# A change to a kernel

A Trainium2 kernel in Tile. Each change is traced through the code before it is run; then its result is given, and at the end why.

## The inputs

From the reference program:

~~~python
D_MODEL = 1024
BATCH = 1
SEQ = 256
DEPTH = 2
GRID_W = 64
CTX_LEN = 256
EPS = 1e-6
MIX_W = D_MODEL
S5_W = D_MODEL // 4
S5_GROUP = 16
S5_GROUPS = S5_W // S5_GROUP
S5_STATE = 64
MLA_V = 64
MLA_W = D_MODEL // 2
MLA_HEADS = MLA_W // MLA_V
MLA_NOPE = 64
MLA_ROPE = 32
MLA_Q_RANK = 384
MLA_KV_RANK = 256
MLA_SCALE = 1.0 / math.sqrt(MLA_NOPE + MLA_ROPE)
ROPE_BASE = 10000.0
Q_BLOCK = 128
HY_W = D_MODEL // 4
HY_ORDER = 2
HY_POS_EMB = 33
HY_FILTER_W = 64
HY_MIN_DECAY = math.log(1e-2) / 1.5
HY_MAX_DECAY = math.log(1e-2) / 0.3
P_IN = S5_W + MLA_Q_RANK + MLA_KV_RANK + MLA_ROPE + 3 * HY_W
MOE_GROUPS = 4
MOE_PER_GROUP = 8
MOE_EXPERTS = MOE_GROUPS * MOE_PER_GROUP
MOE_TOP_K = 2
MOE_HIDDEN = 512
MOE_BLOCK = 256
kernel_name = 'hybrid_s5_mla_hyena_hmoe_diffusion'
~~~

The reference program's inputs, by name, type and shape:

~~~text
x: float32 [1, 256, 1024]
c: float32 [1, 1024]
ctx: float32 [1, 256, 1024]
c_ctx: float32 [1024]
ada_w: float32 [2, 1024, 6144]
ada_b: float32 [2, 6144]
norm1_g: float32 [2, 1024]
norm2_g: float32 [2, 1024]
w_in: float32 [2, 1024, 1696]
s5_lambda_re: float32 [2, 2, 16, 64]
s5_lambda_im: float32 [2, 2, 16, 64]
s5_log_dt: float32 [2, 2, 16]
s5_b_re: float32 [2, 2, 16, 64, 16]
s5_b_im: float32 [2, 2, 16, 64, 16]
s5_c_re: float32 [2, 2, 16, 16, 64]
s5_c_im: float32 [2, 2, 16, 16, 64]
s5_d: float32 [2, 256]
s5_glu_w: float32 [2, 256, 256]
mla_q_norm_g: float32 [2, 384]
mla_kv_norm_g: float32 [2, 256]
mla_w_uq: float32 [2, 384, 768]
mla_w_ukv: float32 [2, 256, 1024]
hy_short_w: float32 [2, 3, 768]
hy_short_b: float32 [2, 768]
hy_f_w1: float32 [2, 33, 64]
hy_f_b1: float32 [2, 64]
hy_f_w2: float32 [2, 64, 64]
hy_f_b2: float32 [2, 64]
hy_f_w3: float32 [2, 64, 1024]
hy_f_b3: float32 [2, 1024]
hy_f_freq: float32 [2, 2, 64]
hy_bias: float32 [2, 2, 256]
mix_norm_g: float32 [2, 1024]
w_out: float32 [2, 1024, 1024]
moe_w_group: float32 [2, 1024, 4]
moe_w_expert: float32 [2, 1024, 32]
moe_w1: float32 [2, 32, 1024, 512]
moe_w3: float32 [2, 32, 1024, 512]
moe_w2: float32 [2, 32, 512, 1024]
final_g: float32 [1024]
~~~

## The kernel

This version passes the check below. Parts that the changes do not touch are left out, as marked.

~~~python
import math
from contextlib import ExitStack
import numpy as np
import concourse.bass as bass
import concourse.tile as tile
from concourse import mybir
F32 = mybir.dt.float32
F32R = mybir.dt.float32r
BF = mybir.dt.bfloat16
I32 = mybir.dt.int32
AF = mybir.ActivationFunctionType
OP = mybir.AluOpType
AX = mybir.AxisListType
D = 1024
NT = 512
NS = 256
KD = 8
EPS = 1e-6
HEADS = 8
SCALE = 1.0 / math.sqrt(96.0)
NE = 32
CAP = 64
MAGIC = 12582912.0
INV2PI = 1.0 / (2.0 * math.pi)
C1 = 6.28125
C2 = 2.0 * math.pi - 6.28125
PI_CLIP = 3.1415925
BIG = 1.0e30
CP_ADAB, CP_N1, CP_N2, CP_QG, CP_KVG, CP_MIX, CP_SW, CP_SB, CP_D = 0, 48, 56, 64, 67, 69, 77, 95, 101
CP_W = 105
def seg(s):
    return slice(s * NS, (s + 1) * NS)
def build(tc, A, dbg=None):
    nc = tc.nc
    dbg = dbg or {}
    ctx = ExitStack()
    cpool = ctx.enter_context(tc.tile_pool(name="cpool", bufs=1))
    wpool = ctx.enter_context(tc.tile_pool(name="wpool", bufs=5))
    ps = ctx.enter_context(tc.tile_pool(name="ps", bufs=8, space=bass.MemoryType.PSUM))
    cnt = [0]
    def uid(n):
        cnt[0] += 1
        return f"{n}_{cnt[0]}"
    def dump(name, ap):
        if name in dbg:
            nc.sync.dma_start(dbg[name], ap)
    def cons(shape, dt=F32, tag=None):
        t = uid(tag or "c")
        return cpool.tile(shape, dt, name=t, tag=t)
    def bank(p=128, n=512, dt=F32):
        return ps.tile([p, n], dt, name=uid("b"), tag="ps")
    def wpage():
        return wpool.tile([128, 1024], F32, name=uid("w"), tag="st")
    def load(src, p=128, pool=None):
        t = pool.tile([128, 1024], F32, name=uid("w"), tag="mw", bufs=15) if pool else wpage()
        n = 1
        for s in src.shape[1:]:
            n *= s
        flat = src
        if len(src.shape) == 3:
            flat = src.rearrange("p a b -> p (a b)")
        nc.sync.dma_start(t[:p, :n], flat)
        return t
    def act(out, in_, f, **kw):
        nc.scalar.activation(out, in_, f, **kw)
    ident = cons([128, 128], tag="ident")
    nc.sync.dma_start(ident, A["ident"])
    sel = cons([128, 2], tag="sel")
    nc.sync.dma_start(sel, A["sel"])
    xT = cons([128, KD, NT], tag="xT")
    nc.sync.dma_start(xT, A["xT"])
    cT = cons([128, KD, 2], tag="cT")
    nc.sync.dma_start(cT, A["cT"])
    ones = cons([128, 128], tag="ones")
    nc.vector.memset(ones, 1.0)
    epsT = cons([128, 1], tag="eps")
    nc.vector.memset(epsT, EPS)
    hpi = cons([128, 1], tag="hpi")
    nc.vector.memset(hpi, math.pi / 2)
    cact = cons([128, KD, 32], tag="cact")
    nc.vector.memset(cact, 0.0)
    act(cact[:, :, 0:2], cT, AF.Silu)
    iotaN = cons([128, NT], tag="iotaN")
    nc.gpsimd.iota(iotaN, pattern=[[1, NT]], base=0, channel_multiplier=0, allow_small_or_imprecise_dtypes=True)
    triu = cons([128, 128], BF, tag="triu")
    trf = cons([128, 128], tag="trf")
    nc.sync.dma_start(trf, A["triu"])
    nc.vector.tensor_copy(triu, trf)
    onesb = cons([128, 128], BF, tag="onesb")
    nc.vector.memset(onesb, 1.0)
    desc = cons([128, 8], tag="desc")
    nc.sync.dma_start(desc, A["desc"])
    tokid = cons([128, 4], tag="tokid")
    nc.sync.dma_start(tokid, A["tokid"])
    chps, mods, A1s, A2s = [], [], [], []
    for i in range(2):
        chp = cons([128, CP_W], tag="chp")
        nc.sync.dma_start(chp, A["chpack"][i])
        chps.append(chp)
        mods.append(cons([128, 48, 2], tag="mod"))
        A1s.append(cons([128, KD, 2], tag="A1"))
        A2s.append(cons([128, KD, 2], tag="A2"))
    def ada_part(i, part):
        b = [bank(), bank()]
        for k in range(KD):
            w = load(A["adaw"][i, part, k])
            q = k % 4
            for h in range(2):
                nc.tensor.matmul(b[h][32 * q:32 * q + 32, :], cact[:, k, :], w[:, h * 512:(h + 1) * 512],
                                 start=(k < 4), stop=(k >= 4), tile_position=(0, 32 * q))
        s = cpool.tile([128, 2, 512], F32, name=uid("adas"), tag="adas")
        act(s[:, 0], b[0], AF.Copy)
        nc.vector.tensor_copy(s[:, 1], b[1])
        o = bank()
        for c in range(KD):
            nc.tensor.matmul(o[:, 2 * c:2 * c + 2], s[:, c // 4, (c % 4) * 128:(c % 4 + 1) * 128], sel,
                             start=True, stop=True)
        m = mods[i][:, part * 8:part * 8 + 8, :]
        nc.vector.tensor_add(m, o[:, 0:16].rearrange("p (a b) -> p a b", b=2),
                             chps[i][:, CP_ADAB + part * 8:CP_ADAB + part * 8 + 8, None].to_broadcast([128, 8, 2]))
        if part in (1, 4):
            t = (A1s if part == 1 else A2s)[i]
            g = chps[i][:, (CP_N1 if part == 1 else CP_N2):][:, 0:8, None].to_broadcast([128, 8, 2])
            nc.vector.scalar_tensor_tensor(t, m, 1.0, g, op0=OP.add, op1=OP.mult)
    def rstd_of(pool, tiles, nch, n=NT):
        b = bank(n=n)
        for j, t in enumerate(tiles):
            sq = pool(512)[:, 0:n]
            act(sq, t, AF.Square)
            nc.tensor.matmul(b, ones, sq, start=(j == 0), stop=(j == len(tiles) - 1))
        r = pool(512)[:, 0:n]
        act(r, b, AF.Sqrt, scale=1.0 / nch, bias=epsT)
        nc.vector.reciprocal(r, r)
        return r
    def modulate(pool, dst, rstd, As, shift, s0):
        for k in range(KD):
            modulate_k(dst[k], k, rstd, As, shift, s0)
    def modulate_k(dst, k, rstd, As, shift, s0):
        o = s0 * NS
        for s in range(s0, 2):
            d = dst[:, s * NS - o:(s + 1) * NS - o]
            nc.vector.scalar_tensor_tensor(d, xT[:, k, seg(s)], As[:, k, s:s + 1],
                                           rstd[:, s * NS - o:(s + 1) * NS - o], op0=OP.mult, op1=OP.mult)
            act(d, d, AF.Identity, bias=shift[:, k, s:s + 1])
    def sin_reduced(pool, x, shape):
        k = pool.tile(shape, F32, name=uid("rk"), tag="rk", bufs=2)
        nc.vector.tensor_scalar(k, x, INV2PI, MAGIC, op0=OP.mult, op1=OP.add)
        nc.vector.tensor_scalar(k, k, MAGIC, None, op0=OP.subtract)
        nc.vector.scalar_tensor_tensor(x, k, -C1, x, op0=OP.mult, op1=OP.add)
        nc.vector.scalar_tensor_tensor(x, k, -C2, x, op0=OP.mult, op1=OP.add)
        nc.vector.tensor_scalar(x, x, PI_CLIP, -PI_CLIP, op0=OP.min, op1=OP.max)
    def mixer(i):
        chp, mod, A1, A2 = chps[i], mods[i], A1s[i], A2s[i]
        s0 = i
        mctx = ExitStack()
        mx = mctx.enter_context(tc.tile_pool(name=f"mx{i}", bufs=23))
        sm = mctx.enter_context(tc.tile_pool(name=f"sm{i}", bufs=1))
        def page(n=1024):
            if n <= 512:
                return mx.tile([128, n], F32, name=uid("hp"), tag="hp", bufs=23)
            return mx.tile([128, n], F32, name=uid("pg"), tag="pg")
        def small(shape, tag=None, dt=F32, bufs=1):
            t = tag or uid("s")
            return sm.tile(shape, dt, name=uid("s"), tag=t, bufs=bufs)
        sp = wpool.tile([128, 1024], F32, name=uid("s5b"), tag="st")
        nc.sync.dma_start(sp, A["s5bc"][i])
        br, bi, cr, ci = (sp[:, j * 256:(j + 1) * 256].rearrange("p (g h) -> p g h", h=16) for j in range(4))
        lam = small([128, 3, 16])
        nc.sync.dma_start(lam, A["s5lam"][i])
        lre, lim, ldt = lam[:, 0], lam[:, 1], lam[:, 2]
        dt = small([128, 16])
        act(dt, ldt, AF.Exp)
        ang = small([128, 16])
        mag = small([128, 16])
        nc.vector.tensor_mul(mag, lre, dt)
        nc.vector.tensor_mul(ang, lim, dt)
# ... lines 177 to 183 left out
        P = small([128, 2, 9, 16])
# ... lines 185 to 187 left out
        nc.vector.tensor_mul(P[:, 1, 1], mag, sn)
        q = small([128, 6, 16])
        nc.vector.tensor_mul(q[:, 0], lre, lre)
        nc.vector.tensor_mul(q[:, 1], lim, lim)
        nc.vector.tensor_add(q[:, 0], q[:, 0], q[:, 1])
        nc.vector.reciprocal(q[:, 0], q[:, 0])
        nc.vector.tensor_scalar(q[:, 1], P[:, 0, 1], -1.0, None, op0=OP.add)
        nc.vector.tensor_mul(q[:, 2], q[:, 1], lre)
        nc.vector.tensor_mul(q[:, 3], P[:, 1, 1], lim)
        nc.vector.tensor_add(q[:, 2], q[:, 2], q[:, 3])
        nc.vector.tensor_mul(q[:, 2], q[:, 2], q[:, 0])
        nc.vector.tensor_mul(q[:, 4], P[:, 1, 1], lre)
        nc.vector.tensor_mul(q[:, 5], q[:, 1], lim)
        nc.vector.tensor_sub(q[:, 4], q[:, 4], q[:, 5])
        nc.vector.tensor_mul(q[:, 4], q[:, 4], q[:, 0])
        qr = q[:, 2, :, None].to_broadcast([128, 16, 16])
        qi = q[:, 4, :, None].to_broadcast([128, 16, 16])
        B = small([128, 2, 16, 16])
        tb = page()
        t1 = tb[:, 0:256].rearrange("p (g h) -> p g h", h=16)
        nc.vector.tensor_mul(B[:, 0], br, qr)
        nc.vector.tensor_mul(t1, bi, qi)
        nc.vector.tensor_sub(B[:, 0], B[:, 0], t1)
        nc.vector.tensor_mul(B[:, 1], bi, qr)
        nc.vector.tensor_mul(t1, br, qi)
        nc.vector.tensor_add(B[:, 1], B[:, 1], t1)
        tp = small([128, 2, 4, 16])
        for n, m in ((1, 1), (2, 2), (4, 4)):
            a_r, a_i = P[:, 0, 1:1 + m], P[:, 1, 1:1 + m]
            b_r = P[:, 0, n:n + 1].to_broadcast([128, m, 16])
            b_i = P[:, 1, n:n + 1].to_broadcast([128, m, 16])
            o_r, o_i = P[:, 0, n + 1:n + 1 + m], P[:, 1, n + 1:n + 1 + m]
            nc.vector.tensor_mul(o_r, a_r, b_r)
# ... lines 221 to 225 left out
        PR = small([128, 2, 9, 16])
# ... lines 227 to 229 left out
        PV = small([128, 2, 8, 16])
        nc.vector.tensor_copy(PV[0:64], P[0:64, :, 7::-1])
        nc.vector.tensor_copy(PV[64:128], P[64:128, :, 0:8])
        L8 = small([128, 2, 2, 16])
        nc.vector.tensor_copy(L8[:, 0, 0], P[:, 0, 8])
        nc.vector.tensor_copy(L8[:, 0, 1], P[:, 0, 8])
        nc.vector.tensor_scalar(L8[:, 1, 0], P[:, 1, 8], -1.0, None, op0=OP.mult)
        nc.vector.tensor_copy(L8[:, 1, 1], P[:, 1, 8])
        R = [[page(), page()], [page(), page()]]
        R0 = small([128, 2, 16, 16])
        V = [[page(), page()], [page(), page()]]
        for hf in range(2):
            gs = slice(hf * 8, hf * 8 + 8)
            def bc(ap, n):
                return ap[:, gs, None, :].to_broadcast([128, 8, n, 16])
            def pw(t, j, n):
                return t[:, j].rearrange("p e g -> p g e")[:, gs, :, None].to_broadcast([128, 8, n, 16])
            def v4(t, n=8):
                return t.rearrange("p (g e h) -> p g e h", g=8, h=16)
            x = page()
            rr, ri = v4(R[0][hf]), v4(R[1][hf])
            prr = PR[:, 0, 1:9].rearrange("p e g -> p g e")[:, gs, :, None].to_broadcast([128, 8, 8, 16])
            pri = PR[:, 1, 1:9].rearrange("p e g -> p g e")[:, gs, :, None].to_broadcast([128, 8, 8, 16])
            nc.vector.tensor_mul(rr, prr, bc(cr, 8))
            nc.gpsimd.tensor_mul(v4(x), pri, bc(ci, 8))
            nc.vector.tensor_sub(rr, rr, v4(x))
            x2 = page()
            nc.vector.tensor_mul(ri, pri, bc(cr, 8))
            nc.gpsimd.tensor_mul(v4(x2), prr, bc(ci, 8))
            nc.vector.scalar_tensor_tensor(R[1][hf], R[1][hf], -1.0, x2, op0=OP.mult, op1=OP.subtract)
            vr, vi = v4(V[0][hf]), v4(V[1][hf])
            x3 = page()
            nc.vector.tensor_mul(vr, pw(PV, 0, 8), bc(B[:, 0], 8))
            nc.gpsimd.tensor_mul(v4(x3), pw(PV, 1, 8), bc(B[:, 1], 8))
            nc.vector.tensor_sub(vr, vr, v4(x3))
            x4 = page()
            nc.vector.tensor_mul(vi, pw(PV, 0, 8), bc(B[:, 1], 8))
            nc.gpsimd.tensor_mul(v4(x4), pw(PV, 1, 8), bc(B[:, 0], 8))
            nc.vector.tensor_add(vi, vi, v4(x4))
        nc.vector.tensor_copy(R0[:, 0], cr)
        nc.vector.tensor_scalar(R0[:, 1], ci, -1.0, None, op0=OP.mult)
        KT = page()
        KTv = KT[:, 0:960].rearrange("p (g d h) -> p g d h", g=4, h=16)
        kps = [bank(), bank(), bank(), bank()]
        BM = [[page(), page()], [page(), page()]]
        for d in range(2):
            for ri in range(2):
                m = BM[d][ri].rearrange("p (g h) -> p g h", g=16)[:, :, 0:32]
                nc.gpsimd.memset(BM[d][ri], 0.0)
                hp = slice(64 * d, 64 * d + 64)
                nc.vector.tensor_copy(BM[d][ri][hp, 0:512].rearrange("p (g h) -> p g h", g=16)[:, :, 0:16],
                                      B[hp, ri])
        for g in range(16):
            qd, g4 = g % 4, g // 4
            for d in range(2):
                b = kps[d * 2 + g4 // 2]
                o = (g4 % 2) * 144
                for ri in range(2):
                    lhs = BM[d][ri][:, g * 32:g * 32 + 32]
                    rows = slice(32 * qd, 32 * qd + 32)
                    nc.tensor.matmul(b[rows, o:o + 16], lhs, R0[:, ri, g], start=(ri == 0), stop=(ri == 1),
                                     tile_position=(0, 32 * qd))
                for ri in range(2):
                    lhs = BM[d][ri][:, g * 32:g * 32 + 32]
                    nc.tensor.matmul(b[rows, o + 16:o + 144], lhs, R[ri][g // 8][:, (g % 8) * 128:(g % 8) * 128 + 128],
                                     start=(ri == 0), stop=(ri == 1), tile_position=(0, 32 * qd))
        eye = small([128, 16])
        nc.sync.dma_start(eye, A["eye16"])
        dg = small([128, 4, 16])
        nc.vector.tensor_mul(dg, eye[:, None, :].to_broadcast([128, 4, 16]),
                             chp[:, CP_D:CP_D + 4, None].to_broadcast([128, 4, 16]))
        for x in range(2):
            f = kps[x][:, 0:288].rearrange("p (g e h) -> p g e h", g=2, h=16)
            bb = kps[2 + x][:, 0:288].rearrange("p (g e h) -> p g e h", g=2, h=16)
            kk = KTv[:, 2 * x:2 * x + 2]
            act(kk[:, :, 0:7], bb[:, :, 2:9], AF.Copy)
            act(kk[:, :, 8:15], f[:, :, 1:8], AF.Copy)
            nc.vector.tensor_add(kk[:, :, 7], f[:, :, 0], dg[:, 2 * x:2 * x + 2])
            nc.vector.tensor_add(kk[:, :, 7], kk[:, :, 7], bb[:, :, 0])
        nc.gpsimd.dma_start(A["kscr"][i], KT[:, 0:960])
        W = [page(), page()]
        for tau in range(8):
            for hf in range(2):
                src = A["kscr"][i].rearrange("(q h) (g d) -> h g q d", h=32, g=4)[
                    0:16, 2 * hf:2 * hf + 2, :, (7 - tau) * 16:(7 - tau) * 16 + 128]
                for g2 in range(2):
                    nc.gpsimd.dma_start(
                        W[hf][tau * 16:tau * 16 + 16, g2 * 512:g2 * 512 + 512].rearrange("p (q d) -> p q d", q=4),
                        src[:, g2])
        fz = page()
        nc.sync.dma_start(fz[0:33, 0:256], A["zT"])
        nc.sync.dma_start(fz[0:33, 256:320], A["fw1"][i])
        nc.sync.dma_start(fz[0:64, 320:388], A["fw2"][i])
        fw3 = load(A["fw3"][i], 65)
        dec = page(512)
        nc.sync.dma_start(dec, A["decay"].rearrange("p a b -> p (a b)"))
        Fm = page()
        nc.sync.dma_start(Fm, A["F"].rearrange("p a b -> p (a b)"))
        IF = page()
        nc.sync.dma_start(IF, A["IF"].rearrange("p a b -> p (a b)"))
        hyb = small([1, 512])
        nc.sync.dma_start(hyb, A["hyb"][i])
        w2b, b1, b2, f1, f2 = fz[0:64, 320:384], fz[0:64, 384:385], fz[0:64, 385:386], fz[0:64, 386:387], fz[0:64, 387:388]
        hA = page()
        hp = bank(64, 256)
        nc.tensor.matmul(hp, fz[0:33, 256:320], fz[0:33, 0:256], start=True, stop=True)
        h1 = hA[0:64, 0:256]
        nc.vector.tensor_scalar(h1, hp, b1, f1, op0=OP.add, op1=OP.mult)
        sin_reduced(sm, h1, [64, 256])
        act(h1, h1, AF.Sin)
        hp = bank(64, 256)
        nc.tensor.matmul(hp, w2b, h1, start=True, stop=True)
        h2 = hA[0:64, 256:512]
        nc.vector.tensor_scalar(h2, hp, b2, f2, op0=OP.add, op1=OP.mult)
        sin_reduced(sm, h2, [64, 256])
        nc.vector.memset(hA[64:65, 256:512], 1.0)
# ... lines 346 to 363 left out
        for r in range(2):
# ... lines 365 to 372 left out
            for t in range(2):
                nc.tensor.matmul(b, Fm[:, t * 512 + 256 + r * 128:t * 512 + 256 + (r + 1) * 128],
                                 dk[:, t * 512:(t + 1) * 512], start=(t == 0), stop=(t == 1))
            act(Kim[:, r * 512:(r + 1) * 512], b, AF.Copy)
        b = bank()
        for t in range(2):
            nc.tensor.matmul(b[0:1, :], Fm[:, t * 512 + 256:t * 512 + 257], sk[:, t * 512:(t + 1) * 512],
                             start=(t == 0), stop=(t == 1))
        nc.vector.memset(Kim[0:1, 0:512], 0.0)
        nc.vector.tensor_copy(KreB[0:1, :], b[0:1, :])
        rstd = rstd_of(page, [xT[:, k, :] for k in range(KD)], D)
        ada_part(i, 0)
        ada_part(i, 1)
        hT = []
        for k in range(KD // 2):
            t = page()
            hT += [t[:, 0:512], t[:, 512:1024]]
        modulate(sm, hT, rstd, A1, mod[:, 0:8, :], 0)
        if f"h{i}" in dbg:
# ... lines 392 to 394 left out
        def project(m, c0=0):
            w = load(A["win"][i, m])
            b = bank(n=NT - c0)
            for k in range(KD):
                nc.tensor.matmul(b, w[:, k * 128:(k + 1) * 128], hT[k][:, c0:], start=(k == 0), stop=(k == KD - 1))
            return b
# ... lines 401 to 417 left out
        U = page()
        for g4 in range(2):
# ... lines 420 to 422 left out
            (nc.vector.tensor_copy if g4 else nc.scalar.copy)(U[:, g4 * 512:(g4 + 1) * 512], b)
        def Ug(g):
            return U[:, (g % 8) * 128 + (g // 8) * 64:(g % 8) * 128 + (g // 8) * 64 + 64]
        Dr = [page(), page()]
        def Dv(s):
            return Dr[s // 32][:, (s % 32) * 32:(s % 32) * 32 + 32].rearrange("p (r g) -> p r g", r=2)
        for ri in range(2):
# ... lines 430 to 447 left out
        S = [page(), page()]
        def Sv(s):
            return S[s // 32][:, (s % 32) * 32:(s % 32) * 32 + 32].rearrange("p (r g) -> p r g", r=2)
        nc.vector.memset(Sv(0), 0.0)
        for s in range(63):
            a1 = sm.tile([128, 2, 16], F32, name=uid("sa"), tag="sa", bufs=2)
            a2 = sm.tile([128, 2, 16], F32, name=uid("sb"), tag="sb", bufs=2)
# ... lines 455 to 459 left out
        for s in range(s0, 2):
            sv = S[s].rearrange("p (c r g) -> p r g c", r=2, g=16)
            for ri in range(2):
                dst = Sc[ri].rearrange("p (g s c) -> p g s c", g=16, s=2)[:, :, s]
                act(dst[0:64], sv[0:64, ri], AF.Copy)
                nc.vector.tensor_copy(dst[64:128], sv[64:128, ri, :, ::-1])
        nch = nq // 8
        o0 = s0 * 32
        Yt = page()
        Ytv = Yt.rearrange("p (t g h) -> p g t h", t=8, g=8)
        for g4 in range(2):
            b = bank()
            for g in range(4):
                for m in range(2):
                    gg = m * 8 + g4 * 4 + g
                    o = b[nch * m:nch * m + nch, g * 128:(g + 1) * 128]
                    for n, (lhs, rhs) in enumerate(((Ug(gg)[:, o0:], W[gg // 8][:, (gg % 8) * 128:(gg % 8 + 1) * 128]),
                                                    (Sc[0][:, gg * 64 + o0:gg * 64 + 64], R[0][gg // 8][:, (gg % 8) * 128:(gg % 8 + 1) * 128]),
                                                    (Sc[1][:, gg * 64 + o0:gg * 64 + 64], R[1][gg // 8][:, (gg % 8) * 128:(gg % 8 + 1) * 128]))):
                        nc.tensor.matmul(o, lhs, rhs, start=(n == 0), stop=(n == 2), tile_position=(0, nch * m))
            rw = slice(0, 2 * nch)
            (nc.vector.tensor_copy if g4 else nc.scalar.copy)(
                Ytv[rw, g4 * 4:g4 * 4 + 4], b[rw].rearrange("p (g t h) -> p g t h", g=4, t=8))
        ys = page()
        ysv = ys[:, 0:2 * nq].rearrange("p (m c t) -> p m t c", m=2, t=8)
        for t4 in range(2):
            b = bank()
            for t in range(4):
                nc.tensor.transpose(b[:, t * 2 * nch:(t + 1) * 2 * nch],
                                    Yt[0:2 * nch, (t4 * 4 + t) * 128:(t4 * 4 + t + 1) * 128],
                                    ident[0:2 * nch, 0:2 * nch])
            bv = b[:, 0:8 * nch].rearrange("p (t m c) -> p t m c", t=4, m=2)
            for m in range(2):
# ... lines 493 to 591 left out
        for hp in range(HEADS // 2):
            ob = bank(n=nq)
            for hh in range(2):
                h = hp * 2 + hh
                st = sm.tile([128, 4, 4], F32, name=uid("st"), tag="st", bufs=2)
# ... lines 597 to 620 left out
                PT = page()
# ... lines 622 to 628 left out
                if s0 == 0:
                    PC = page(512)
# ... lines 631 to 650 left out
        nsg = 2 - s0
        def tokmajor(src):
            out = []
            for t in range(2):
                b = bank(n=nq)
                for s in range(nsg):
                    for m in range(2):
                        nc.tensor.transpose(b[:, s * 256 + m * 128:s * 256 + (m + 1) * 128],
                                            src[m][:, s * NS + t * 128:s * NS + (t + 1) * 128], ident)
                o = page(512)[:, 0:nq]
                (nc.vector.tensor_copy if t else nc.scalar.copy)(o, b)
                out.append(o)
            return out
        cur = tokmajor(hz[0:2])
        x1 = tokmajor(hz[2:4])
        yhy = []
        for o_ in range(2):
            X = []
            for m in range(4):
                b = bank(n=nq)
                for t in range(2):
                    nc.tensor.matmul(b, Fm[:, t * 512 + m * 128:t * 512 + (m + 1) * 128], cur[t], start=(t == 0), stop=(t == 1))
                X.append(b)
            Yf = []
            for r in range(2):
                ko = slice(r * 512 + o_ * 256, r * 512 + o_ * 256 + 256)
                def kb(t, sl=ko):
                    return t[:, None, sl].to_broadcast([128, nsg, 256])
                krB = kb(KreB, slice(o_ * 256, o_ * 256 + 256)) if r == 0 else kb(Kre)
                def sv(t):
                    return t.rearrange("p (s c) -> p s c", c=256)
# ... lines 682 to 699 left out
            else:
                for m in range(2):
                    b = bank(n=nq)
                    for s in range(nsg):
                        for k in range(4):
                            nc.tensor.matmul(b[:, s * NS:(s + 1) * NS], Yf[k][:, s * 256 + m * 128:s * 256 + (m + 1) * 128],
                                             IF[:, k * 256:(k + 1) * 256], start=(k == 0), stop=(k == 3))
                    nc.vector.tensor_mul(hz[4 + m], hz[4 + m], b)
                    yhy.append(hz[4 + m])
# ... lines 709 to 711 left out
        Y = []
        for tl, n in ((ytl, 256), (ymla, 512), (yhy, 256)):
            r = rstd_of(page, tl, n, nq)
            for t in tl:
                j = len(Y)
                nc.vector.scalar_tensor_tensor(t, t, chp[:, CP_MIX + j:CP_MIX + j + 1], r, op0=OP.mult, op1=OP.mult)
                Y.append(t)
        ada_part(i, 2)
        for m in range(KD):
            w = load(A["wout"][i, m])
            b = bank(n=nq)
            for k in range(KD):
                nc.tensor.matmul(b, w[:, k * 128:(k + 1) * 128], Y[k], start=(k == 0), stop=(k == KD - 1))
            for s in range(s0, 2):
                nc.vector.scalar_tensor_tensor(xT[:, m, seg(s)], b[:, s * NS - cq0:(s + 1) * NS - cq0],
                                               mod[:, 16 + m, s:s + 1], xT[:, m, seg(s)], op0=OP.mult, op1=OP.add)
        if f"xm{i}" in dbg:
            nc.sync.dma_start(dbg[f"xm{i}"], xT)
        return mctx
    def moe(i):
        chp, mod, A2 = chps[i], mods[i], A2s[i]
        s0 = i
        c0 = s0 * NS
        n = NT - c0
        nt = n // 128
        mctx = ExitStack()
        mo = mctx.enter_context(tc.tile_pool(name=f"mo{i}", bufs=1))
        pctx = ExitStack()
        pr = pctx.enter_context(tc.tile_pool(name=f"mr{i}", bufs=1))
        def half(k=512):
            return pr.tile([128, k], F32, name=uid("hf"), tag="hf", bufs=6)
        def keep(shape, dt=F32):
            t = uid("k")
            return mo.tile(shape, dt, name=t, tag=t)
        ada_part(i, 3)
        ada_part(i, 4)
        rstd = rstd_of(half, [xT[:, k, c0:] for k in range(KD)], D, n)
        rw = pr.tile([128, KD, 36], F32, name=uid("rw"), tag="rw")
        nc.sync.dma_start(rw, A["router"][i])
        hH = keep([128, nt, D], F32R)
        hL = keep([128, nt, D], F32R)
        lg = bank(36, n)
        for k in range(KD):
            t = half()[:, 0:n]
            modulate_k(t, k, rstd, A2, mod[:, 24:32, :], s0)
            nc.tensor.matmul(lg, rw[:, k, :], t, start=(k == 0), stop=(k == KD - 1))
            b = bank()
            for j in range(nt):
                nc.tensor.transpose(b[:, j * 128:(j + 1) * 128], t[:, j * 128:(j + 1) * 128], ident)
            bv = b[:, 0:n].rearrange("p (t c) -> p t c", c=128)
            hv = hH[:, :, k * 128:(k + 1) * 128]
            act(hv, bv, AF.Copy)
            nc.vector.tensor_sub(hL[:, :, k * 128:(k + 1) * 128], bv, hv.bitcast(F32))
        lgs = pr.tile([36, n], F32, name=uid("lgs"), tag="lgs")
# ... lines 766 to 769 left out
        L = pr.tile([128, nt, 36], F32, name=uid("L"), tag="L")
# ... lines 771 to 773 left out
        def sc(*shape):
            t = uid("r")
            return pr.tile([128, nt] + list(shape), F32, name=t, tag=t)
        def first_max(v, w, onehot, m):
            nc.vector.tensor_reduce(m, v, axis=AX.X, op=OP.max)
            nc.vector.tensor_tensor(onehot, v, m.to_broadcast([128, nt, w]), op=OP.is_equal)
            nc.vector.tensor_mul(onehot, onehot, desc[:, None, 0:w].to_broadcast([128, nt, w]))
            d = sc(1)
            nc.vector.tensor_reduce(d, onehot, axis=AX.X, op=OP.max)
            nc.vector.tensor_tensor(onehot, onehot, d.to_broadcast([128, nt, w]), op=OP.is_equal)
# ... lines 784 to 788 left out
        nc.vector.tensor_reduce(gs, ge, axis=AX.X, op=OP.add)
# ... lines 790 to 799 left out
        g1, g2 = sc(1), sc(1)
        nc.vector.tensor_sub(g2, v2, v1)
        act(g2, g2, AF.Exp)
        nc.vector.tensor_scalar(g1, g2, 1.0, None, op0=OP.add)
# ... lines 804 to 818 left out
        maskb = pr.tile([128, nt, NE], BF, name=uid("mb"), tag="mb")
# ... lines 820 to 826 left out
        nc.vector.scalar_tensor_tensor(pos, b[:, 0:nt * NE].rearrange("p (t e) -> p t e", e=NE), 1.0, maskf,
                                       op0=OP.add, op1=OP.mult)
        nc.vector.tensor_scalar(pos, pos, -1.0, None, op0=OP.add)
        b = bank()
        for t in range(nt):
            nc.tensor.matmul(b[0:1, 0:NE], onesb[:, 0:1], maskb[:, t, :], start=(t == 0), stop=(t == nt - 1))
        counts = keep([1, NE], I32)
        nc.vector.tensor_copy(counts, b[0:1, 0:NE])
        aux = keep([128, nt, NE, 4], F32R)
        nc.vector.memset(aux[:, :, :, 3].bitcast(F32), 0.0)
        nc.vector.tensor_copy(aux[:, :, :, 0], tokid[:, 0:nt, None].to_broadcast([128, nt, NE]))
        nc.vector.tensor_copy(aux[:, :, :, 1], gatef)
        nc.vector.tensor_sub(aux[:, :, :, 2], gatef, aux[:, :, :, 1].bitcast(F32))
        ada_part(i, 5)
        pctx.close()
        if f"pos{i}" in dbg:
            nc.sync.dma_start(dbg[f"pos{i}"], pos)
        def wk(shape, tag, bufs, dt=F32):
            return mo.tile(shape, dt, name=uid(tag), tag=tag, bufs=bufs)
        def expert(X, w13, w2):
            b = bank()
            for k in range(KD):
                for h in range(2):
                    nc.tensor.matmul(b[64 * h:64 * h + 64, :], X[:, k, :], w13[k][:, h * 512:(h + 1) * 512],
                                     start=(k == 0), stop=(k == KD - 1), tile_position=(0, 64 * h))
            h_ = wk([128, 256], "h", 2)
# ... lines 853 to 855 left out
            for j in range(2):
                nc.tensor.transpose(b[:, j * 128:(j + 1) * 128], h_[:, j * 128:(j + 1) * 128], ident)
            hT = wk([128, 2, 128], "hT", 2)
            nc.vector.tensor_copy(hT, b[:, 0:256].rearrange("p (a b) -> p a b", a=2))
# ... lines 860 to 866 left out
        def slot_info(G, ax):
            b = bank()
            for t in range(nt):
                nc.tensor.matmul(b[:, 0:ax.shape[2] * 4], G[t], ax[:, t].rearrange("p e c -> p (e c)"),
                                 start=(t == 0), stop=(t == nt - 1))
            return b
        def residual(b, k):
            for s in range(s0, 2):
                nc.vector.scalar_tensor_tensor(xT[:, k, seg(s)], b[:, s * NS - c0:(s + 1) * NS - c0],
                                               mod[:, 40 + k, s:s + 1], xT[:, k, seg(s)], op0=OP.mult, op1=OP.add)
        for e0 in range(0, NE, 4):
            G = wk([128, nt, 4, CAP], "G", 1, F32R)
# ... lines 879 to 881 left out
            for k2 in range(KD // 2):
                b = bank()
                for kk in range(2):
                    k = k2 * 2 + kk
                    for t in range(nt):
                        for j, hs in enumerate((hH, hL)):
                            nc.tensor.matmul(b[:, kk * 256:(kk + 1) * 256], hs[:, t, k * 128:(k + 1) * 128],
                                             G[:, t].rearrange("p e c -> p (e c)"),
                                             start=(t == 0 and j == 0), stop=(t == nt - 1 and j == 1))
                bv = b.rearrange("p (k e c) -> p k e c", k=2, e=4)
                for e in range(4):
                    (nc.vector.tensor_copy if e % 2 else nc.scalar.copy)(X4[e][:, k2 * 2:k2 * 2 + 2, :], bv[:, :, e])
            Ys, GTs = [], []
            for e in range(e0, e0 + 4):
                r = (e - e0) % 2
                w13 = [load(A["w13"][i, e, k], pool=mo) for k in range(KD)]
                w2 = [load(A["w2"][i, e, k], pool=mo) for k in range(4)]
                if r == 0:
                    bi = slot_info([G[:, t, e - e0:e - e0 + 2, :].rearrange("p e c -> p (e c)") for t in range(nt)],
                                   aux[:, :, e:e + 2, :])
                    idx = wk([128, 1], "idx", 2)
                    nc.vector.tensor_copy(idx, bi[:, 0:1])
                    wt = wk([128, 4], "wt", 2)
# ... lines 905 to 909 left out
                    Y = [wk([128, D], "Y", 4, F32R) for _ in range(2)]
                b = expert(X4[e - e0], w13, w2)
                for h in range(2):
                    rows = slice(64 * h, 64 * h + 64)
# ... lines 914 to 917 left out
                if r == 1:
                    GT = wk([128, n], "GT", 2, F32R)
# ... lines 920 to 923 left out
                with tc.If(v > CAP):
                    off = wk([128, 1], "off", 1)
                    nc.vector.memset(off, 0.0)
                    with tc.For_i(CAP, v, CAP):
# ... lines 928 to 939 left out
                        X = wk([128, KD, CAP], "X", 6)
# ... lines 941 to 969 left out
    with tc.tile_pool(name="fin", bufs=1) as fin:
        r = rstd_of(lambda k: fin.tile([128, k], F32, name=uid("fh"), tag="fh", bufs=4),
                    [xT[:, k, NS:] for k in range(KD)], D, NS)
        fg = fin.tile([128, KD], F32, name="fg", tag="fg")
        nc.sync.dma_start(fg, A["fg"])
        o = fin.tile([128, KD, NS], F32, name="fo", tag="fo")
# ... lines 976 to 979 left out
def prep(inputs):
# ... lines 981 to 983 left out
    def pk(a):
        return a.reshape(a.shape[:-1] + (a.shape[-1] // 128, 128))
# ... lines 986 to 1008 left out
    def ch(a):
        return a.reshape(2, -1, 128).transpose(0, 2, 1)
# ... lines 1011 to 1015 left out
    def dp(a):
        return a.reshape(2, 2, 16, 64, -1).transpose(0, 1, 3, 2, 4).reshape(2, 128, -1)
# ... lines 1018 to 1041 left out
    Fm = np.concatenate([np.cos(ang), -np.sin(ang)], 1)
# ... lines 1043 to 1046 left out
    IF = np.concatenate([wgt * np.cos(ang.T), -wgt * np.sin(ang.T)], 0)
    IF[256] = (-1.0) ** z(256) / 512
    o["IF"] = c(IF.reshape(4, 128, 256).transpose(1, 0, 2).astype(np.float32))
    rows = np.repeat(z(4), 64).astype(np.float32)
    colv = np.tile(z(64), 4).astype(np.float32)
# ... lines 1052 to 1054 left out
    for j in range(32):
        an[j] = (rows if j < 16 else colv) * inv[j % 8]
        sg[j] = -1.0 if j % 16 < 8 else 1.0
    o["rope"] = c(np.stack([np.tile(np.cos(an), (4, 1)), np.tile(sg * np.sin(an), (4, 1))], 1).astype(np.float32))
    t = np.linspace(0.0, 1.0, 256, dtype=np.float32)[:, None]
    fq = np.linspace(1e-4, 15, 16, dtype=np.float32)
    pa = ((2.0 * math.pi * z(256, dtype=np.float32) / 256)[:, None] * fq).astype(np.float32)
    o["zT"] = c(np.concatenate([t, np.cos(pa), -np.sin(pa)], -1).T.astype(np.float32))
    dl = np.abs(np.linspace(math.log(1e-2) / 1.5, math.log(1e-2) / 0.3, 256, dtype=np.float32))
    o["decay"] = c(np.exp(-t * dl).astype(np.float32).reshape(2, 128, 256).transpose(1, 0, 2))
    return o
_KSCR = (2, 128, 960)
def kernel(**inputs):
    import concourse.bacc as bacc
    from concourse.bass_utils import run_bass_kernel_spmd
    nc = bacc.Bacc("TRN2", target_bir_lowering=False, num_devices=1)
    arrays, A = {}, {}
    for name, a in prep(inputs).items():
        arrays["in_" + name] = a
        A[name] = nc.dram_tensor("in_" + name, a.shape, F32, kind="ExternalInput").ap()
    A["out"] = nc.dram_tensor("out_0", (128, KD, NS), F32, kind="ExternalOutput").ap()
    A["kscr"] = nc.dram_tensor("kscr", _KSCR, F32, kind="Internal").ap()
    with tile.TileContext(nc) as tc:
        build(tc, A)
    r = run_bass_kernel_spmd(nc, [arrays], core_ids=[0])
    o = r.results[0]["out_0"]
    return np.ascontiguousarray(o.transpose(2, 1, 0).reshape(1, NS, D))
~~~

## The check

Each version is built for the chip and then run in the instruction-level simulator with its race detector on. The run must end, and the outputs must be finite and agree with the reference within bounds. A version can fail by a data race, a semaphore race, a deadlock, NaN or inf, wrong values, a read of memory that it has not written, or a refusal by the build. The simulator fills memory that was never written with NaN and refuses most reads of bytes that still belong to an earlier tile. Tile gives a tile its slot at its first write; tiles of one tag take their slots in the order in which the code first writes them, while other ready work may be reordered; a deadlock over slots is found when the kernel is built. The race detector takes semaphore waits and drains, with what follows from them, as order. Queue order serves between TensorE's matmuls and transposes, except in the row-tile case below; on another engine it does not order a compute instruction's write after an earlier compute instruction's read, whatever the distance. It also counts as data races, when nothing orders them, two engines on one PSUM bank and 32-partition quadrant, reads included; two matmuls from different row tiles of one tiling mode into one bank and quadrant; and two Pool instructions in which different Q7 cores both read or both write the same 16 partitions, the cores being counted from each operand's start partition. A wait on an engine's compute instruction covers its earlier compute instructions. Most reads of SBUF or PSUM bytes last written under another tensor's name are refused, padding included.

## Change 1, to the kernel above

~~~diff
--- before.py
+++ after.py
@@ -26,6 +26,7 @@
 C2 = 2.0 * math.pi - 6.28125
 PI_CLIP = 3.1415925
 BIG = 1.0e30
+NPAGE, NHALF = 20, 20
 CP_ADAB, CP_N1, CP_N2, CP_QG, CP_KVG, CP_MIX, CP_SW, CP_SB, CP_D = 0, 48, 56, 64, 67, 69, 77, 95, 101
 CP_W = 105
 def seg(s):
@@ -35,7 +36,7 @@
     dbg = dbg or {}
     ctx = ExitStack()
     cpool = ctx.enter_context(tc.tile_pool(name="cpool", bufs=1))
-    wpool = ctx.enter_context(tc.tile_pool(name="wpool", bufs=5))
+    wpool = ctx.enter_context(tc.tile_pool(name="wpool", bufs=12))
     ps = ctx.enter_context(tc.tile_pool(name="ps", bufs=8, space=bass.MemoryType.PSUM))
     cnt = [0]
     def uid(n):
@@ -52,7 +53,7 @@
     def wpage():
         return wpool.tile([128, 1024], F32, name=uid("w"), tag="st")
     def load(src, p=128, pool=None):
-        t = pool.tile([128, 1024], F32, name=uid("w"), tag="mw", bufs=15) if pool else wpage()
+        t = pool.tile([128, 1024], F32, name=uid("w"), tag="mw") if pool else wpage()
         n = 1
         for s in src.shape[1:]:
             n *= s
@@ -83,9 +84,9 @@
     iotaN = cons([128, NT], tag="iotaN")
     nc.gpsimd.iota(iotaN, pattern=[[1, NT]], base=0, channel_multiplier=0, allow_small_or_imprecise_dtypes=True)
     triu = cons([128, 128], BF, tag="triu")
-    trf = cons([128, 128], tag="trf")
-    nc.sync.dma_start(trf, A["triu"])
-    nc.vector.tensor_copy(triu, trf)
+    trf = wpage()
+    nc.sync.dma_start(trf[:, 0:128], A["triu"])
+    nc.vector.tensor_copy(triu, trf[:, 0:128])
     onesb = cons([128, 128], BF, tag="onesb")
     nc.vector.memset(onesb, 1.0)
     desc = cons([128, 8], tag="desc")
@@ -100,7 +101,7 @@
         mods.append(cons([128, 48, 2], tag="mod"))
         A1s.append(cons([128, KD, 2], tag="A1"))
         A2s.append(cons([128, KD, 2], tag="A2"))
-    def ada_part(i, part):
+    def ada_part(i, part, tmp):
         b = [bank(), bank()]
         for k in range(KD):
             w = load(A["adaw"][i, part, k])
@@ -108,26 +109,30 @@
             for h in range(2):
                 nc.tensor.matmul(b[h][32 * q:32 * q + 32, :], cact[:, k, :], w[:, h * 512:(h + 1) * 512],
                                  start=(k < 4), stop=(k >= 4), tile_position=(0, 32 * q))
-        s = cpool.tile([128, 2, 512], F32, name=uid("adas"), tag="adas")
-        act(s[:, 0], b[0], AF.Copy)
-        nc.vector.tensor_copy(s[:, 1], b[1])
-        o = bank()
-        for c in range(KD):
-            nc.tensor.matmul(o[:, 2 * c:2 * c + 2], s[:, c // 4, (c % 4) * 128:(c % 4 + 1) * 128], sel,
-                             start=True, stop=True)
         m = mods[i][:, part * 8:part * 8 + 8, :]
-        nc.vector.tensor_add(m, o[:, 0:16].rearrange("p (a b) -> p a b", b=2),
-                             chps[i][:, CP_ADAB + part * 8:CP_ADAB + part * 8 + 8, None].to_broadcast([128, 8, 2]))
+        for h in range(2):
+            s = tmp(512)
+            (nc.vector.tensor_copy if h else nc.scalar.copy)(s, b[h])
+            o = bank()
+            for c in range(4):
+                nc.tensor.transpose(o[:, c * 128:(c + 1) * 128], s[:, c * 128:(c + 1) * 128], ident)
+            ov = o.rearrange("p (c q r) -> p c r q", c=4, q=4)[:, :, 0:2, :]
+            nc.vector.tensor_reduce(m[:, 4 * h:4 * h + 4, :, None], ov, axis=AX.X, op=OP.add)
+        nc.vector.tensor_add(m, m, chps[i][:, CP_ADAB + part * 8:CP_ADAB + part * 8 + 8, None].to_broadcast([128, 8, 2]))
         if part in (1, 4):
             t = (A1s if part == 1 else A2s)[i]
             g = chps[i][:, (CP_N1 if part == 1 else CP_N2):][:, 0:8, None].to_broadcast([128, 8, 2])
             nc.vector.scalar_tensor_tensor(t, m, 1.0, g, op0=OP.add, op1=OP.mult)
     def rstd_of(pool, tiles, nch, n=NT):
-        b = bank(n=n)
-        for j, t in enumerate(tiles):
+        acc = None
+        for t in tiles:
             sq = pool(512)[:, 0:n]
             act(sq, t, AF.Square)
-            nc.tensor.matmul(b, ones, sq, start=(j == 0), stop=(j == len(tiles) - 1))
+            if acc is not None:
+                nc.gpsimd.tensor_add(sq, sq, acc)
+            acc = sq
+        b = bank(n=n)
+        nc.tensor.matmul(b, ones, acc, start=True, stop=True)
         r = pool(512)[:, 0:n]
         act(r, b, AF.Sqrt, scale=1.0 / nch, bias=epsT)
         nc.vector.reciprocal(r, r)
@@ -153,11 +158,11 @@
         chp, mod, A1, A2 = chps[i], mods[i], A1s[i], A2s[i]
         s0 = i
         mctx = ExitStack()
-        mx = mctx.enter_context(tc.tile_pool(name=f"mx{i}", bufs=23))
+        mx = mctx.enter_context(tc.tile_pool(name=f"mx{i}", bufs=NPAGE))
         sm = mctx.enter_context(tc.tile_pool(name=f"sm{i}", bufs=1))
         def page(n=1024):
             if n <= 512:
-                return mx.tile([128, n], F32, name=uid("hp"), tag="hp", bufs=23)
+                return mx.tile([128, n], F32, name=uid("hp"), tag="hp", bufs=NHALF)
             return mx.tile([128, n], F32, name=uid("pg"), tag="pg")
         def small(shape, tag=None, dt=F32, bufs=1):
             t = tag or uid("s")
@@ -202,8 +207,8 @@
         nc.vector.tensor_mul(q[:, 4], q[:, 4], q[:, 0])
         qr = q[:, 2, :, None].to_broadcast([128, 16, 16])
         qi = q[:, 4, :, None].to_broadcast([128, 16, 16])
-        B = small([128, 2, 16, 16])
-        tb = page()
+        B = page(512).rearrange("p (r g h) -> p r g h", r=2, g=16)
+        tb = page(512)
         t1 = tb[:, 0:256].rearrange("p (g h) -> p g h", h=16)
         nc.vector.tensor_mul(B[:, 0], br, qr)
         nc.vector.tensor_mul(t1, bi, qi)
@@ -236,7 +241,7 @@
         nc.vector.tensor_scalar(L8[:, 1, 0], P[:, 1, 8], -1.0, None, op0=OP.mult)
         nc.vector.tensor_copy(L8[:, 1, 1], P[:, 1, 8])
         R = [[page(), page()], [page(), page()]]
-        R0 = small([128, 2, 16, 16])
+        R0 = page(512).rearrange("p (r g h) -> p r g h", r=2, g=16)
         V = [[page(), page()], [page(), page()]]
         for hf in range(2):
             gs = slice(hf * 8, hf * 8 + 8)
@@ -271,10 +276,9 @@
         KT = page()
         KTv = KT[:, 0:960].rearrange("p (g d h) -> p g d h", g=4, h=16)
         kps = [bank(), bank(), bank(), bank()]
-        BM = [[page(), page()], [page(), page()]]
+        BM = [[page(512), page(512)], [page(512), page(512)]]
         for d in range(2):
             for ri in range(2):
-                m = BM[d][ri].rearrange("p (g h) -> p g h", g=16)[:, :, 0:32]
                 nc.gpsimd.memset(BM[d][ri], 0.0)
                 hp = slice(64 * d, 64 * d + 64)
                 nc.vector.tensor_copy(BM[d][ri][hp, 0:512].rearrange("p (g h) -> p g h", g=16)[:, :, 0:16],
@@ -306,16 +310,16 @@
             act(kk[:, :, 8:15], f[:, :, 1:8], AF.Copy)
             nc.vector.tensor_add(kk[:, :, 7], f[:, :, 0], dg[:, 2 * x:2 * x + 2])
             nc.vector.tensor_add(kk[:, :, 7], kk[:, :, 7], bb[:, :, 0])
-        nc.gpsimd.dma_start(A["kscr"][i], KT[:, 0:960])
-        W = [page(), page()]
+        for qd in range(4):
+            nc.gpsimd.dma_start(A["kscr"][i][:, qd], KT[32 * qd:32 * qd + 16, 0:960])
+        W = mx.tile([128, 2048], F32, name=uid("W"), tag="W", bufs=1)
         for tau in range(8):
-            for hf in range(2):
-                src = A["kscr"][i].rearrange("(q h) (g d) -> h g q d", h=32, g=4)[
-                    0:16, 2 * hf:2 * hf + 2, :, (7 - tau) * 16:(7 - tau) * 16 + 128]
-                for g2 in range(2):
-                    nc.gpsimd.dma_start(
-                        W[hf][tau * 16:tau * 16 + 16, g2 * 512:g2 * 512 + 512].rearrange("p (q d) -> p q d", q=4),
-                        src[:, g2])
+            nc.gpsimd.dma_start(W[tau * 16:tau * 16 + 16, :].rearrange("p (g d) -> p g d", g=16),
+                                A["kscr"][i].rearrange("h q (g d) -> h (q g) d", g=4)[
+                                    :, :, (7 - tau) * 16:(7 - tau) * 16 + 128])
+        def Wg(g):
+            j = (g % 4) * 4 + g // 4
+            return W[:, j * 128:(j + 1) * 128]
         fz = page()
         nc.sync.dma_start(fz[0:33, 0:256], A["zT"])
         nc.sync.dma_start(fz[0:33, 256:320], A["fw1"][i])
@@ -325,9 +329,7 @@
         nc.sync.dma_start(dec, A["decay"].rearrange("p a b -> p (a b)"))
         Fm = page()
         nc.sync.dma_start(Fm, A["F"].rearrange("p a b -> p (a b)"))
-        IF = page()
-        nc.sync.dma_start(IF, A["IF"].rearrange("p a b -> p (a b)"))
-        hyb = small([1, 512])
+        hyb = page(512)[0:1, :]
         nc.sync.dma_start(hyb, A["hyb"][i])
         w2b, b1, b2, f1, f2 = fz[0:64, 320:384], fz[0:64, 384:385], fz[0:64, 385:386], fz[0:64, 386:387], fz[0:64, 387:388]
         hA = page()
@@ -381,8 +383,9 @@
         nc.vector.memset(Kim[0:1, 0:512], 0.0)
         nc.vector.tensor_copy(KreB[0:1, :], b[0:1, :])
         rstd = rstd_of(page, [xT[:, k, :] for k in range(KD)], D)
-        ada_part(i, 0)
-        ada_part(i, 1)
+        if i == 0:
+            ada_part(0, 0, page)
+            ada_part(0, 1, page)
         hT = []
         for k in range(KD // 2):
             t = page()
@@ -473,7 +476,7 @@
                 for m in range(2):
                     gg = m * 8 + g4 * 4 + g
                     o = b[nch * m:nch * m + nch, g * 128:(g + 1) * 128]
-                    for n, (lhs, rhs) in enumerate(((Ug(gg)[:, o0:], W[gg // 8][:, (gg % 8) * 128:(gg % 8 + 1) * 128]),
+                    for n, (lhs, rhs) in enumerate(((Ug(gg)[:, o0:], Wg(gg)),
                                                     (Sc[0][:, gg * 64 + o0:gg * 64 + 64], R[0][gg // 8][:, (gg % 8) * 128:(gg % 8 + 1) * 128]),
                                                     (Sc[1][:, gg * 64 + o0:gg * 64 + 64], R[1][gg // 8][:, (gg % 8) * 128:(gg % 8 + 1) * 128]))):
                         nc.tensor.matmul(o, lhs, rhs, start=(n == 0), stop=(n == 2), tile_position=(0, nch * m))
@@ -661,6 +664,10 @@
                 (nc.vector.tensor_copy if t else nc.scalar.copy)(o, b)
                 out.append(o)
             return out
+        Fm = page()
+        nc.sync.dma_start(Fm, A["F"].rearrange("p a b -> p (a b)"))
+        IF = page()
+        nc.sync.dma_start(IF, A["IF"].rearrange("p a b -> p (a b)"))
         cur = tokmajor(hz[0:2])
         x1 = tokmajor(hz[2:4])
         yhy = []
@@ -716,7 +723,7 @@
                 j = len(Y)
                 nc.vector.scalar_tensor_tensor(t, t, chp[:, CP_MIX + j:CP_MIX + j + 1], r, op0=OP.mult, op1=OP.mult)
                 Y.append(t)
-        ada_part(i, 2)
+        ada_part(i, 2, page)
         for m in range(KD):
             w = load(A["wout"][i, m])
             b = bank(n=nq)
@@ -743,8 +750,8 @@
         def keep(shape, dt=F32):
             t = uid("k")
             return mo.tile(shape, dt, name=t, tag=t)
-        ada_part(i, 3)
-        ada_part(i, 4)
+        ada_part(i, 3, half)
+        ada_part(i, 4, half)
         rstd = rstd_of(half, [xT[:, k, c0:] for k in range(KD)], D, n)
         rw = pr.tile([128, KD, 36], F32, name=uid("rw"), tag="rw")
         nc.sync.dma_start(rw, A["router"][i])
@@ -837,8 +844,12 @@
         nc.vector.tensor_copy(aux[:, :, :, 0], tokid[:, 0:nt, None].to_broadcast([128, nt, NE]))
         nc.vector.tensor_copy(aux[:, :, :, 1], gatef)
         nc.vector.tensor_sub(aux[:, :, :, 2], gatef, aux[:, :, :, 1].bitcast(F32))
-        ada_part(i, 5)
+        ada_part(i, 5, half)
+        if i == 0:
+            ada_part(1, 0, half)
+            ada_part(1, 1, half)
         pctx.close()
+        mb = mctx.enter_context(tc.tile_pool(name=f"mb{i}", bufs=12))
         if f"pos{i}" in dbg:
             nc.sync.dma_start(dbg[f"pos{i}"], pos)
         def wk(shape, tag, bufs, dt=F32):
@@ -894,8 +905,8 @@
             Ys, GTs = [], []
             for e in range(e0, e0 + 4):
                 r = (e - e0) % 2
-                w13 = [load(A["w13"][i, e, k], pool=mo) for k in range(KD)]
-                w2 = [load(A["w2"][i, e, k], pool=mo) for k in range(4)]
+                w13 = [load(A["w13"][i, e, k], pool=(mb if e % 2 else None)) for k in range(KD)]
+                w2 = [load(A["w2"][i, e, k], pool=(mb if e % 2 else None)) for k in range(4)]
                 if r == 0:
                     bi = slot_info([G[:, t, e - e0:e - e0 + 2, :].rearrange("p e c -> p (e c)") for t in range(nt)],
                                    aux[:, :, e:e + 2, :])
@@ -1063,7 +1074,7 @@
     dl = np.abs(np.linspace(math.log(1e-2) / 1.5, math.log(1e-2) / 0.3, 256, dtype=np.float32))
     o["decay"] = c(np.exp(-t * dl).astype(np.float32).reshape(2, 128, 256).transpose(1, 0, 2))
     return o
-_KSCR = (2, 128, 960)
+_KSCR = (2, 16, 4, 960)
 def kernel(**inputs):
     import concourse.bacc as bacc
     from concourse.bass_utils import run_bass_kernel_spmd
~~~

### Trace

**Step 1. The diff in order.**
- `NPAGE, NHALF = 20, 20`: mixer tags "pg" and "hp" go from 23 to 20 slots each.
- `wpool`: 5 to 12 slots of 4 KiB, tag "st". `load` with a pool uses tag "mw" at that pool's `bufs`.
- `trf`: now a `wpage()`, columns 0:128.
- `ada_part`: takes `tmp`; `s` is two 512-wide tiles; four transposes and a `tensor_reduce` replace the `sel` matmuls.
- `rstd_of`: squares added on Pool, then one `ones` matmul.
- `B`, `tb`, `R0`, `BM`, `hyb`: "hp" tiles.
- `kscr`: (2,16,4,960); four stores; `W` is one [128,2048] tile, tag "W"; reads go through `Wg`.
- `IF` loads late, and `Fm` is loaded a second time there.
- `ada_part(1,0)` and `(1,1)` move into `moe(0)`.
- `moe`: pool `mb` of 12; even experts load from "st", odd ones from `mb`.

**Step 2. Layout in ada_part.** For k=0, q=0 starts rows 0:32; k=3 starts rows 96:128; k=4 returns to rows 0:32 and k=7 ends rows 96:128. Every row of both banks is written. Row 32q+r holds batch r for k=q and q+4; r=2..31 are zeros from the `cact` memset. After the transpose, `o[p, c*128+32q+r]` holds channel 512h+128c+p. The view `"p (c q r) -> p c r q"` gives r=32; cut to 0:2 it is [128,4,2,4], reduced over q to [128,4,2,1]. The target `m[:, 4*h:4*h+4, :, None]` has that shape. Chunk 4h+c matches the old index c in 0..7. The input is fp32 PSUM read by VectorE, the output fp32 SBUF: legal.

**Step 3. PSUM in ada_part.** Does a later transpose's start spoil an earlier one in bank `o`? The Trainium skill's PSUM page says that first_mm clears bits and not data, and that four transposes packed into one bank are fine since nothing accumulates. `b` takes two banks and each `o` one, out of 8, and each `o` is released by its reduce. The bank `o` is read only by VectorE. `ident` is [128,128] fp32, loaded at the top.

**Step 4. rstd_of.** First trip: `acc` is None, no add. Second: `nc.gpsimd.tensor_add(sq, sq, acc)`, both SBUF. Last (k=7): `acc` holds the full sum of squares per partition, and `matmul(b, ones, acc, start=True, stop=True)` sums over partitions; same mathematics. Can Pool cores cross? All operands start at partition 0, so core k stays on its own 16 partitions. The ScalarE square precedes it through a tracked dependency on `sq`, and the matmul waits on the last add. Slots needed together: previous `acc` and current `sq`, with `r` written only after the matmul has read the last `acc`: two against 6 in `half` and 4 in `fin`.

**Step 5. kscr and W.** The bank layout puts group g at quadrant g%4, block g//4. `KT` rows 32qd+h, columns g4*240+d. Store qd: `A["kscr"][i][:, qd]` is [16,960], source `KT[32*qd:32*qd+16, 0:960]`, equal. Those rows are written by the `kk` copies: slices 0:7, 7 and 8:15 cover all 15. Read: `"h q (g d) -> h (q g) d"` with q stride 960 and g stride 240; 4*240=960, so the merge is uniform. Tau=0 takes columns 112:240, tau=3 takes 64:192, tau=7 takes 0:128; all are within 240. The destination is [16,16,128]. Index q*4+g4 equals `j = (g % 4) * 4 + g // 4`: gg=0 gives 0, gg=5 gives 5, gg=6 gives 9, gg=15 gives 15. All 128 partitions by 2048 columns are filled.

Are reads ordered after four stores? The DMA page states that two DMAs on one queue are not ordered, so completion waits are needed. Each read overlaps all four stores on the same DRAM tensor, and Tile derives dependencies from accesses and generates the semaphores; nothing here hides the access from it.

**Step 6. Moved small tiles.** `B` and `R0` split 512 as 2*16*16. `B` is written in both halves before `BM` copies it. `BM[...][:, g*32:g*32+32]` at g=15 ends at 512, the memset's full width. `hyb` is row 0 only, loaded at [1,512]; its readers are left out. `trf[:, 0:128]` is written and read alike.

**Step 7. Fm and IF.** The first `Fm` serves the filter spectra; the rebind stands before the `tokmajor` calls and the `X` matmuls. `IF` has its first visible use in the inverse transform. Both are loaded before those reads.

**Step 8. Page slots.** In the span between the filters and attention, "pg" loses `IF`, `Fm` and the two `W` pages: four fewer against a cut of three. Around the kernel build it also loses four `BM` pages. At the Hyena stage `Fm` and `IF` return, but R, V, W, U, Dr and S have had their last visible use. "hp" gains `B`, `tb`, `R0`, four `BM`, `hyb` and ada temporaries, mostly dead before the attention tiles. Lines 493 to 650 are partly left out, so its peak cannot be counted.

**Step 9. Modulation order.** `mods[1]` parts 0 and 1 and `A1s[1]` are written in `moe(0)` before `pctx.close()`, so `half` is open; mixer 1 comes later and only reads them. `mixer(0)` still runs its own. They live in `cpool`, so they persist.

**Step 10. Expert weights.** e=0 fills all 12 "st" slots (8+4), e=1 all 12 "mw", e=2 waits for e=0's last reader, including its `If` body. No visible line in that span takes another "st" page. The expert lines are partly left out. `mb` opens after `pr` closes and above `mo`, so the nesting is in order.

**Step 11. Mixer space, in bytes per partition.** cpool: 21216 plus 1920 for the per-layer tiles = 23136. wpool 49152. mx: 20*4096 + 20*2048 + 8192 = 131072. Sum 203360. Visible `sm`: lam to mag 384, P 1152, q 384, tp 512, PR 1152, PV 1024, L8 256, eye 64, dg 256, rk 2048, sa/sb/st 640 = 7872. Total 211232 against about 212992 (208 KiB): 1760 left for hidden `sm` tiles. Visible hints there (`sn` and its like) are 64 bytes each. Tight, with no visible excess.

**Step 12. MoE space.** hH and hL 32 KiB, aux 2, G 4, Y 16, X 12, GT 4, h and hT 4: near 75 KiB. With cpool 23, wpool 48 and mb 48 this is about 194 KiB, under 208.

**Step 13. Weighing.** No visible line gives a wrong index, an unwritten read or an illegal operand. The remaining risks are a build refusal over the 1760 bytes and a slot deadlock in the "hp" tag, both resting on hidden lines. The riskiest new access is the `W` read of `kscr` after four separate stores, closed by Tile's dependency on the overlapping DRAM accesses and by `Wg` matching the (q g) order. The forecast is a pass.

Verdict before the run: it passes the check (chance of passing: 77 in 100).

### Result

The version passed the check.

## Why change 1 passed

A near version was refused by the build:

~~~text
ValueError: Not enough space for pool "sm0" with 7.8125 kb per partition, max_allocated=0 in MemoryType.SB. There was 5.25 kb per partition left
  Pool allocated at kernel.py:162
  line 1089, in kernel: build(tc, A)
  line 990, in build: ctx.close()
~~~

From that version to this one:

~~~diff
--- before.py
+++ after.py
@@ -27,5 +27,5 @@
 PI_CLIP = 3.1415925
 BIG = 1.0e30
-NPAGE, NHALF = 21, 20
+NPAGE, NHALF = 20, 20
 CP_ADAB, CP_N1, CP_N2, CP_QG, CP_KVG, CP_MIX, CP_SW, CP_SB, CP_D = 0, 48, 56, 64, 67, 69, 77, 95, 101
 CP_W = 105
~~~

The change could most easily have broken on SBUF space in mixer 0. `wpool` grows to 12 slots of 4096 bytes (49152), and tag "W" adds 8192. The line that keeps it in bounds is `NPAGE, NHALF = 20, 20`, used by `bufs=NPAGE` in the "mx" pool.

The near version differs only in `NPAGE` = 21. Its message says that "sm0" needs 7.8125 KiB (8000 bytes) with 5.25 KiB (5376 bytes) left, a shortfall of 2624. One page fewer frees 4096 bytes, so 9472 are left and "sm0" fits with 1472 to spare. Moving `B`, `R0` and `hyb` from `small` to `page(512)` keeps "sm0" small. Removing "adas" from `cpool` (4096 bytes) is also needed: restored with the rest unchanged, it would leave "sm0" 2624 bytes short. Removing `trf` (512 bytes) is not needed by itself: restored alone, it would still leave 960 bytes (both by arithmetic, not run).

The deciding rule, that every open pool must fit in what is left of the partition, comes from the message. The Trainium skill's SBUF page gives only about 208 KiB usable. That 20 "pg" and 20 "hp" slots are enough for the live tiles is shown by the pass, since some of their users are not printed.

On a chip. No chip run of this version is shown, and a pass in the simulator leaves that open.

The trace in hindsight. Step 11 decided it, by naming space in the mixer as the narrow place. Its "1760 left" is slightly off. The near version's open pools sum to 207456 bytes; with the 5376 left, the limit is 212832, not 212992. So 1600 bytes remained beyond the trace's 211232. The real "sm0" is 8000 bytes against 7872 visible, so unprinted tiles take 128 and 1472 stay free.

Step 8 left the "hp" peak uncounted and step 10 rested on partly unprinted expert lines. The pass settles both: no slot deadlock in this version. It also settles the unprinted readers of `hyb` in step 6.

To carry over. When a change trades slot counts between pools, add up in bytes every pool open at the same time, with tile padding, up to the last pool opened, and check separately that the reduced tag still has enough slots for its live tiles.
